# A change to a kernel

A Trainium2 kernel in raw Bass. Each change is traced through the code before it is run; then its result is given, and at the end why.

## The inputs

From the reference program:

~~~python
D_MODEL = 1024
BATCH = 1
SEQ = 128
DEPTH = 2
DEC_BATCH = 1
DEC_SEQ = 512
PAST_LEN = 128
GRID_W = 64
N_BRANCH = 3
BRANCH_W = D_MODEL // 2
HY_ORDER = 2
HY_WIDTH = BRANCH_W
HY_POS_BANDS = 16
HY_POS_DIM = 1 + 2 * HY_POS_BANDS
HY_FILT_HIDDEN = 64
HY_DECAY_TARGET = 1e-2
HY_FAST_DECAY = 0.3
HY_SLOW_DECAY = 1.5
NA_HEADS = 8
NA_HEAD_DIM = BRANCH_W // NA_HEADS
NA_WIN_ROWS = 8
NA_WIN_COLS = 16
DA_HEADS = 8
DA_HEAD_DIM = BRANCH_W // (2 * DA_HEADS)
DA_V_DIM = 2 * DA_HEAD_DIM
D_FF = -(-(8 * D_MODEL) // (3 * 256)) * 256
IN_W = 3 * HY_WIDTH + 3 * BRANCH_W + 3 * BRANCH_W + N_BRANCH * D_MODEL
ROPE_BASE = 10000.0
EPS = 1e-6
Q_BLOCK = 128
NEG_INF = -1e30
kernel_name = 'hybrid_diffusion_trunk_step'
~~~

The reference program's inputs, by name, type and shape:

~~~text
x_prompt: float32 [1, 128, 1024]
x_sample: float32 [1, 512, 1024]
cache_na_k: float32 [1, 2, 128, 8, 64]
cache_na_v: float32 [1, 2, 128, 8, 64]
cache_da_k: float32 [1, 2, 128, 8, 64]
cache_da_v: float32 [1, 2, 128, 8, 64]
c: float32 [1, 1024]
c_ctx: float32 [1024]
w_ada: float32 [2, 1024, 6144]
b_ada: float32 [2, 6144]
norm_mix: float32 [2, 1024]
norm_ffn: float32 [2, 1024]
w_in: float32 [2, 1024, 7680]
hy_conv_w: float32 [2, 3, 1536]
hy_conv_b: float32 [2, 1536]
hy_filt_w1: float32 [2, 33, 64]
hy_filt_b1: float32 [2, 64]
hy_filt_w2: float32 [2, 64, 64]
hy_filt_b2: float32 [2, 64]
hy_filt_w3: float32 [2, 64, 2048]
hy_filt_freq: float32 [2, 64]
hy_bias: float32 [2, 2, 512]
na_rpb: float32 [2, 8, 15, 31]
da_lambda: float32 [2, 4, 32]
da_subln: float32 [2, 64]
w_lift: float32 [2, 3, 512, 1024]
w_out: float32 [2, 1024, 1024]
w_ffn_in: float32 [2, 1024, 5632]
w_ffn_out: float32 [2, 2816, 1024]
norm_final: float32 [1024]
~~~

## The kernel

This version passes the check below. Parts that the changes do not touch are left out, as marked.

~~~python
import math
from contextlib import ExitStack
import numpy as np
import concourse.bass as bass
from concourse import mybir
F32 = mybir.dt.float32
F32R = mybir.dt.float32r
BF16 = mybir.dt.bfloat16
ALU = mybir.AluOpType
ACT = mybir.ActivationFunctionType
AX = mybir.AxisListType.X
DEPTH = 2
D = 1024
KD = D // 128
C = 128
L = 512
T = C + L
HALF = T // 2
# ... lines 19 to 21 left out
HEADS = 8
# ... lines 23 to 26 left out
KF = DFF // 128
KFH = KF // 2
# ... lines 29 to 32 left out
DA_SCALE = 32 ** -0.5
TW = T + 2
LAT0 = C + 1
N_UHY, N_NA, N_DA, N_MERGE, N_OUT = 12, 12, 12, 36, 8
N_FIN, N_FOUT = 2 * KFH, KFH
S_UHY = 0
S_NA = S_UHY + N_UHY
S_DA = S_NA + N_NA
S_MERGE = S_DA + N_DA
S_LAST = S_MERGE + 24
S_OUT = S_MERGE + N_MERGE
S_FFN = S_OUT + N_OUT
STRIPS = S_FFN + 2 * (N_FIN + N_FOUT)
# ... lines 46 to 56 left out
P_BADA, P_NMIX, P_NFFN, P_CW, P_CB, P_HB, P_END = 0, 48, 56, 64, 100, 112, 120
R_SUB, R_LAM, R_LI, R_END = 0, 64, 192, 194
W_LA, W_LB, W_CA, W_CB, W_EPS, W_M0, W_H0, W_END = 0, 1, 2, 3, 4, 5, 9, 11
def build(nc, a):
    ctx = ExitStack()
    with ctx:
# ... lines 63 to 65 left out
        def keep(name, shape, dt):
            size = int(np.prod(shape[1:])) * (2 if dt == BF16 else 4)
            t = nc.alloc_sbuf_tensor_at(name, list(shape), dt, offset=top[0])
            top[0] += -(-size // 32) * 32
            return t
# ... lines 71 to 73 left out
        whi = [keep(f"whi{i}", [128, KD, 128], F32R) for i in range(2)]
        wlo = [nc.alloc_sbuf_tensor_at(f"wlo{i}", [128, KD, 128], F32R, offset=off_raw + 4096 * i) for i in range(3)]
        ident = keep("ident", [128, 128], F32)
        identb = keep("identb", [128, 128], BF16)
        ones = keep("ones", [128, 128], F32)
# ... lines 79 to 81 left out
        wcol = keep("wcol", [128, W_END], F32)
        pars = keep("pars", [128, DEPTH, P_END], F32)
        reps = keep("reps", [128, DEPTH, R_END], F32)
        nfin = keep("nfin", [128, KD], F32)
        mod = keep("mod", [128, 48, 2], F32)
        amod = keep("amod", [128, 2, KD, 2], F32)
        mraw = keep("mraw", [128, 2 * N_ADA], F32)
        linvs = keep("linvs", [128, DEPTH, 16], F32)
        mx = keep("mx", [128, 4], F32)
        sums = keep("sums", [128, 2, 40], F32)
        rsum = keep("rsum", [128, 2, 40], F32)
        sum2, rsum2 = (t[:, :, :].rearrange("p a n -> p (a n)") for t in (sums, rsum))
# ... lines 94 to 99 stand in the diff
            off = base + int(round(kib * 1024))
            assert off % 4 == 0 and off + size <= nc.sbuf_usable_end, (name, off + size)
            return nc.alloc_sbuf_tensor_at(name, list(shape), dt, offset=off)
        hhi = at("hhi", 0, [128, KD, T], F32R)
        hlo = at("hlo", 20, [128, KD, T], F32R)
# ... lines 105 to 126 left out
        ada = [[at(f"ada{s}{i}", k + 4 * i, [128, D]) for i in range(ADA_SLOTS[s])]
               for s, k in enumerate((144.25, 140, 136.5))]
        cond = [at(f"cond{s}", k, [128, 2, D]) for s, k in enumerate((92, 81, 124.5))]
# ... lines 130 to 138 stand in the diff
        yhy_lo = at("yhy_lo", 40, [128, KB, T], F32R)
        zt = at("zt", 101.5, [128, NT, BW])
# ... lines 141 to 175 left out
        mghi = at("mghi", 111.5, [128, KD, T], F32R)
        mglo = at("mglo", 131.5, [128, KD, T], F32R)
        sig = [at(f"sig{i}", 91 + 2.5 * i, [128, T]) for i in range(2)]
        macc = at("macc", 96, [128, 2, T])
        ahi = at("ahi", 57.5, [128, KFH, T], F32R)
        alo = at("alo", 86, [128, KFH, T], F32R)
        silu = [at(f"silu{i}", 114.5 + 2.5 * i, [128, T]) for i in range(2)]
        gact = [at(f"gact{i}", 119.5 + 2.5 * i, [128, T]) for i in range(2)]
        xo = at("xo", 57.5, [128, KD, T])
        PS = ctx.enter_context(nc.psum_tensor("PS", [128, 8, 512], F32))
# ... lines 186 to 189 left out
        def pair(p):
            return PS[:, 2 * p:2 * p + 2, 0:HALF]
        def halves(ap):
            return ap.rearrange("p (h n) -> p h n", h=2)
# ... lines 194 to 199 left out
        s_xin = sem("x_in")
# ... lines 201 to 205 left out
        w_split = sem("strip_split")
        w_used = sem("strip_used")
# ... lines 208 to 210 left out
        s_out = sem("outputs_out")
# ... lines 212 to 220 left out
        s_spev = sem("spectrum_kept")
# ... lines 222 to 226 left out
        s_modr = sem("mod_ready")
        s_sq = sem("squares")
        s_ssa = sem("squares_added")
        s_ss = sem("square_sums")
        s_rt = sem("root")
        s_t = sem("normed")
        s_hi = sem("h_hi")
        s_h = sem("h_ready")
        s_u = sem("uhy_sum")
        s_uraw = sem("uhy_raw")
        s_uconv = sem("uhy_conv")
        s_zeo = sem("z_folded")
# ... lines 239 to 244 left out
        s_zb = sem("z_bias")
        s_zn = sem("z_next")
        s_yhi = sem("yhy_hi_done")
        s_yhy = sem("yhy_done")
        s_nq = sem("na_qk_sum")
        s_nqe = sem("na_qk_kept")
        s_nv = sem("na_v_sum")
# ... lines 252 to 263 left out
        s_dq = sem("da_qk_sum")
        s_dqe = sem("da_qk_raw")
        s_drope = sem("da_rope")
        s_dv = sem("da_v_sum")
        s_dve = sem("da_v_kept")
        s_dcache = sem("da_cache_in")
        s_lamv = sem("lambda_dots")
        s_lame = sem("lambda_exp")
# ... lines 272 to 279 left out
        s_dss = sem("da_square_sums")
        s_dsr = sem("da_root")
        s_don = sem("da_out_normed")
# ... lines 283 to 293 left out
        s_lused = sem("lift_used")
        s_gate = sem("gate_sum")
        s_sig = sem("gate_sigmoid")
        s_macc = sem("merged")
        s_mhi = sem("merged_hi")
        s_mg = sem("merged_done")
        s_o = sem("out_sum")
        s_x = sem("x_added")
        s_fi = sem("ffn_in_sum")
        s_silu = sem("ffn_silu")
        s_gact = sem("ffn_product")
        s_ahi = sem("ffn_hi")
        s_act = sem("ffn_act")
        s_f = sem("ffn_out_sum")
# ... lines 308 to 318 stand in the diff
        def steps_before(n):
            return min(5 * n, 40) + max(0, (312 * (min(n, 40) - 8)) // 32)
        def halves_in(steps):
            g, r = divmod(steps, 48)
            return 8 * g + (r // 8 if r < 32 else 4 + (r - 32) // 4)
        def nth(lay, s, n):
            return lay * per[s.num] + n
# ... lines 326 to 333 left out
        def _(sp):
# ... lines 335 to 342 left out
            for dst, src in ((pars[:, :, :], a["par"]), (reps[:, :, :], a["rep"]), (ident[:, :], a["ident"]),
                             (identb[:, :], a["identb"]), (maskb[:, :, :], a["maskb"]), (ropec[:, :], a["ropec"]),
                             (ropes[:, :], a["ropes"]), (nfin[:, :], a["nfin"])):
                sp.dma_start(dst, src).then_inc(s_const, 16)
            def ada_load(m):
                j = m % ADA_SLOTS[0]
                if m >= ADA_SLOTS[0]:
                    sp.wait_ge(ada_used[0], m - ADA_SLOTS[0] + 1)
                sp.dma_start(ada[0][j][:, :], a["w_ada"][0, m]).then_inc(ada_in[0][j], 16)
            def strip_load(n):
                if n >= 3:
                    sp.wait_ge(w_used, n - 1)
                sp.dma_start(wraw[n % 3][:, :, :].rearrange("p k n -> p (k n)"), a["w_strips"][n]).then_inc(w_in[n % 3], 16)
            for m in range(ADA_SLOTS[0]):
                ada_load(m)
            sp.dma_start(x[:, :, :], a["x_in"]).then_inc(s_xin, 16)
            for n in range(3):
                strip_load(n)
            for m in range(ADA_SLOTS[0], N_ADA1):
# ... lines 362 to 371 stand in the diff
                raw, hi, lo = (w[:, :, :].rearrange("p k n -> p (k n)") for w in (wraw[n % 3], whi[n % 2], wlo[n % 3]))
                if n in HI_ON_ACT:
# ... lines 374 to 380 stand in the diff
                nc.gpsimd.tensor_tensor(lo, raw, hi, ALU.subtract).then_inc(w_split, 1)
        @block.tensor
        def _(pe):
            def tiles_of(lay, idx, work, ready=None):
                n = lay * STRIPS + idx
# ... lines 386 to 393 stand in the diff
                            ins = pe.matmul(out[:, h, :], w[:, kt, :], mv[:, h * HALF:(h + 1) * HALF],
                                            start=start and m == 0, stop=stop and m == 2)
                            if t == m == h == 0:
# ... lines 397 to 402 stand in the diff
            def v_strips(lay, idx0, done):
                for s in range(4):
                    n = lay * STRIPS + idx0 + s
                    pe.wait_ge(w_split, n + 1)
                    for kk in range(2):
                        k = 2 * s + kk
                        wv = [w[:, 4 * kk:4 * kk + 4, :] for w in (whi[n % 2], wlo[n % 3])]
                        for i in range(NT):
                            for m, (hp, w) in enumerate(((hhi, wv[0]), (hhi, wv[1]), (hlo, wv[0]))):
                                ins = pe.matmul(PS[:, i, :], hp[:, k, i * 128:(i + 1) * 128], w,
                                                start=(k == 0 and m == 0), stop=(k == KD - 1 and m == 2))
# ... lines 414 to 425 stand in the diff
                    pe.wait_ge(s_fsin, lay + 1)
                for h in range(2):
                    ins = pe.matmul(PS[0:HID, 2 * lay + h, 0:HALF], w[:, :],
                                    src[0:w.shape[0], h * HALF:(h + 1) * HALF], start=True, stop=True)
# ... lines 430 to 453 left out
            def filter_spectra(lay, o, half):
                u = 2 * lay + o
                pe.wait_ge(s_heo, 2 * u + half + 1)
                for n in (range(N_A, 12) if half else range(N_A)):
# ... lines 458 to 463 left out
                    for r, i in enumerate(tiles):
                        if fc == 0:
                            w = {"A": cctab[:, :], "B": cstab[:, :], "alt": cstab[:, 0:1]}[kind]
                        else:
                            cols = slice((fc - 1) * 128, fc * 128) if kind != "alt" else slice(0, 1)
# ... lines 469 to 485 left out
            filter_spectra(0, 1, 1)
            filter_spectra(1, 0, 0)
# ... lines 488 to 505 stand in the diff
                        if i == 0:
                            if o == 0:
                                pe.wait_ge(s_uconv, nth(lay, s_uconv, 4))
                                pe.wait_ge(s_uraw, nth(lay, s_uraw, 12))
                            else:
                                pe.wait_ge(s_zn, nth(lay, s_zn, 4))
                        else:
                            pe.wait_ge(s_zeo, nth(lay, s_zeo, 4 * o + 4))
                        for c in range(KB):
                            src = uhy[:, c, 0:128] if i == 0 else \
# ... lines 516 to 720 left out
                for mp in range(4):
                    for m in range(2):
                        g = 2 * mp + m
                        if g >= 2:
                            pe.wait_ge(s_sig, nth(lay, s_sig, g - 1))
                        tiles_of(lay, S_LAST + 3 * mp + m, h_work(2 + m, s_gate))
                    if mp == 0:
                        pe.wait_ge(s_yda, nth(lay, s_yda, 5))
                    else:
                        pe.wait_ge(s_lused, nth(lay, s_lused, 2 * mp))
# ... lines 731 to 793 stand in the diff
                    act.wait_ge(ada_used[s], n - ADA_SLOTS[s] + 1)
                act.dma_start(ada[s][j][:, :], a["w_ada"][lm]).then_inc(ada_in[s][j], 16)
            for lay in range(DEPTH):
                for dst, src in ((fw1[lay][:, :], a["fw1"][lay]), (fw2[lay][:, :], a["fw2"][lay]),
                                 (fvec[lay][:, :], a["fvec"][lay])):
                    act.dma_start(dst, src).then_inc(s_fpar, 16)
# ... lines 800 to 810 left out
            def keep_spectrum(lay, o, n):
# ... lines 812 to 821 left out
                if kind == "alt":
                    act.drain()
                    st = hst[first % N_HST]
                    A(st[0:1, :], ps[0:1, :], ACT.Copy, scale=0.5 / (L if fc else C)).then_inc(s_spev, 1)
                    part = 2
                else:
# ... lines 828 to 833 left out
                    st = hst[first % N_HST]
# ... lines 835 to 838 left out
                    ins.then_inc(s_spev, 1)
                act.wait_ge(s_spev, g + 1)
                act.dma_start(spectra[lay, o, fc, :, part, :], st[:, :]).then_inc(s_spout[first % N_HST], 16)
            for lay in range(DEPTH):
                for o in range(2):
                    for n in range(12):
                        keep_spectrum(lay, o, n)
                        if lay == o == 1:
# ... lines 847 to 858 stand in the diff
            act.wait_ge(s_csd, 16)
# ... lines 860 to 879 stand in the diff
                        act.wait_ge(s_uconv, nth(lay, s_uconv, n - 1))
                    r = rawu[n % 2]
                    g = grid(r[:, LAT0 + 1:LAT0 + 1 + L])
                    p0, p1 = pair((n + 3) % 4)[:, 0, :], pair((n + 3) % 4)[:, 1, :]
                    A(r[:, 1:1 + C], p0[:, 0:C], ACT.Copy)
                    A(g[:, 0], rows_of(p0[:, C:C + 128]), ACT.Copy)
                    A(g[:, 1, 0:4], rows_of(p0[:, C + 128:HALF]), ACT.Copy)
                    A(g[:, 1, 4:8], rows_of(p1[:, 0:64]), ACT.Copy)
                    A(g[:, 2:4], p1[:, 64:HALF].rearrange("p (b r c) -> p b r c", b=2, c=BLK),
                      ACT.Copy).then_inc(s_uraw, 1)
                for o in range(2):
# ... lines 891 to 904 left out
                    for c in range(KB):
# ... lines 906 to 909 left out
                        A(ztmp[c % 2][:, 0:T + 1], uhy[:, c, 0:T + 1], ACT.Copy,
                          scale=pars[:, lay, P_HB + 4 * o + c:P_HB + 4 * o + c + 1]).then_inc(s_zb, 1)
# ... lines 912 to 998 left out
                def early_sigmoid(e):
# ... lines 1000 to 1002 left out
                    m, cols = r // 2, slice(r % 2 * HALF, (r % 2 + 1) * HALF)
# ... lines 1004 to 1013 left out
                for n in range(41):
# ... lines 1015 to 1020 left out
                    ready = halves_in(steps_before(n) + 2 * (steps_before(n + 1) - steps_before(n)) // 3)
# ... lines 1022 to 1025 left out
                A(ssq[:, :], ssq[:, :], ACT.Sqrt, bias=wcol[:, W_EPS:W_EPS + 1],
                  scale=1.0 / 64).then_inc(s_dsr, 1)
# ... lines 1028 to 1033 left out
                for qb in range(NT):
                    act.wait_ge(s_doT, nth(lay, s_doT, qb + 1))
                    A(yda_hi[:, :, qb * 128:(qb + 1) * 128], PS[:, qb % 2, :].rearrange("p (c n) -> p c n", c=KB),
                      ACT.Copy).then_inc(s_dyhi, 1)
                early_out(3)
                for i in range(4):
                    for m in range(2):
                        g = i * 2 + m
                        act.wait_ge(s_gate, nth(lay, s_gate, g + 1))
                        if g >= 2:
                            act.wait_ge(s_lused, nth(lay, s_lused, g - 1))
                        A(halves(sig[m][:, :]), pair(2 + m), ACT.Sigmoid).then_inc(s_sig, 1)
                    for m in range(2):
                        act.wait_ge(s_macc, nth(lay, s_macc, i * 2 + m + 1))
                        A(mghi[:, 2 * i + m, :], macc[:, m, :], ACT.Copy).then_inc(s_mhi, 1)
                    if i < 3:
# ... lines 1050 to 1063 stand in the diff
                        act.wait_ge(s_fi, nth(lay, s_fi, c + 1))
                        if c >= 2:
                            act.wait_ge(s_gact, nth(lay, s_gact, c - 1))
                        A(halves(silu[j % 2][:, :]), pair(2 * (j % 2)), ACT.Silu).then_inc(s_silu, 1)
                        act.wait_ge(s_gact, nth(lay, s_gact, c + 1))
                        A(ahi[:, j, :], gact[j % 2][:, :], ACT.Copy).then_inc(s_ahi, 1)
                        for k in range(2 * c + 8, 2 * c + 10) if f else range(c + 3, c + 4):
                            if c and k < len(late):
                                ada_load(2, LATE0[lay] + k, late[k])
                    if f == 0:
# ... lines 1074 to 1105 stand in the diff
                for c in range(2):
                    dve.drain()
                    ins = V.tensor_tensor_reduce(adap[s][:, :], ada[s][j][:, :], cond[s][:, c, :], 1.0, 0.0,
                                                 ALU.mult, ALU.add, mraw[:, 2 * m + c:2 * m + c + 1])
                ins.then_inc(ada_used[s], 1)
            def modulation(lay, m0, m1):
                dve.drain()
                V.tensor_tensor(mod[:, m0:m1, :], mraw[:, 2 * m0:2 * m1].rearrange("p (m s) -> p m s", s=2),
# ... lines 1114 to 1116 left out
            def norm_scale(lay, w):
                g = pars[:, lay, P_NMIX + 8 * w:P_NMIX + 8 * w + 8].unsqueeze(2).broadcast_to([128, KD, 2])
                V.scalar_tensor_tensor(amod[:, w], mod[:, 24 * w + 8:24 * w + 16, :], 1.0, g,
                                       ALU.add, ALU.mult).then_inc(s_modr, 1)
# ... lines 1121 to 1200 left out
                ada_dot(0, m, m)
            dve.wait_ge(s_const, 16 * 8)
# ... lines 1203 to 1214 stand in the diff
                    V.tensor_tensor(zeo[:, c, 0, :], lo, hi, ALU.add)
                    V.tensor_tensor(zeo[:, c, 1, :], lo, hi, ALU.subtract).then_inc(s_zeo, 1)
                for n in range(12):
                    dve.wait_ge(s_uraw, nth(lay, s_uraw, n + 1))
                    r, u = rawu[n % 2], uhy[:, n, 0:T + 1]
                    V.tensor_scalar(u, r[:, 1:T + 2], par[:, P_CW + 12 + n:P_CW + 13 + n],
                                    par[:, P_CB + n:P_CB + n + 1], ALU.mult, ALU.add)
# ... lines 1222 to 1224 left out
                    V.scalar_tensor_tensor(u, r[:, 2:T + 3], par[:, P_CW + 24 + n:P_CW + 25 + n], u,
                                           ALU.mult, ALU.add).then_inc(s_uconv, 1)
                    if n < 4:
                        fold(n)
                for o in range(2):
# ... lines 1230 to 1241 left out
                    for c in range(KB):
# ... lines 1243 to 1247 left out
                        lo, hi = t[:, LAT0:LAT0 + 256], t[:, LAT0 + 511:LAT0 + 255:-1]
# ... lines 1249 to 1389 left out
                for n in range(41):
# ... lines 1391 to 1396 left out
                    ready = halves_in(steps_before(n) + 2 * (steps_before(n + 1) - steps_before(n)) // 3)
# ... lines 1398 to 1418 left out
                for qb in range(NT):
                    dve.wait_ge(s_dyhi, nth(lay, s_dyhi, qb + 1))
                    cols = slice(qb * 128, (qb + 1) * 128)
                    V.tensor_tensor(yda_lo[:, :, cols], PS[:, qb % 2, :].rearrange("p (c n) -> p c n", c=KB),
                                    yda_hi[:, :, cols], ALU.subtract).then_inc(s_yda, 1)
                for i in range(4):
                    for m in range(2):
                        g = i * 2 + m
                        dve.wait_ge(s_lift, nth(lay, s_lift, g + 1))
                        dve.wait_ge(s_sig, nth(lay, s_sig, g + 1))
                        dve.wait_ge(s_back, nth(lay, s_back, 16 * (i + 1)))
                        V.tensor_tensor(halves(sig[m][:, :]), halves(sig[m][:, :]), pair(m), ALU.mult)
                        dve.drain()
                        V.tensor_tensor(macc[:, m, :], macc[:, m, :], sig[m][:, :], ALU.add).then_inc(s_lused, 1)
                        dve.drain().then_inc(s_macc, 1)
                    for m in range(2):
# ... lines 1435 to 1454 stand in the diff
                    if done == 0:
                        dve.wait_ge(s_cond[1], 16 * (lay + 1))
                    ada_dot(2, LATE0[lay] + done, m)
                    if done == KD - 1:
                        modulation(lay, N_ADA2, N_ADA)
                    if done == len(late) - 1 > KD:
# ... lines 1461 to 1463 left out
                for f in range(2):
                    for j in range(KFH):
# ... lines 1466 to 1468 left out
                        V.tensor_tensor(halves(gact[j % 2][:, :]), halves(silu[j % 2][:, :]), pair(2 * (j % 2) + 1),
                                        ALU.mult).then_inc(s_gact, 1)
                        dve.wait_ge(s_ahi, nth(lay, s_ahi, c + 1))
                        V.tensor_tensor(alo[:, j, :], gact[j % 2][:, :], ahi[:, j, :],
                                        ALU.subtract).then_inc(s_act, 1)
                        for _ in range(1 + f):
# ... lines 1475 to 1481 stand in the diff
                            for _ in range(2):
                                if done < len(late):
                                    late_dot()
# ... lines 1485 to 1502 stand in the diff
    for bits in (10, 10):
        scale = 2.0 ** (bits - math.ceil(math.log2(rest)))
        part = math.floor(rest * scale) / scale
        parts.append(part)
# ... lines 1507 to 1590 left out
    def cols(w, c0, k=KD):
# ... lines 1592 to 1661 left out
~~~

## The check

Each version is built for the chip and then run in the instruction-level simulator with its race detector on. The run must end, and the outputs must be finite and agree with the reference within bounds. A version can fail by a data race, a semaphore race, a deadlock, NaN or inf, wrong values, a read of memory that it has not written, or a refusal by the build. The simulator fills memory that was never written with NaN and refuses most reads of bytes that still belong to an earlier tile. The race detector takes semaphore waits and drains, with what follows from them, as order. Queue order serves between TensorE's matmuls and transposes, except in the row-tile case below; on another engine it does not order a compute instruction's write after an earlier compute instruction's read, whatever the distance. It also counts as data races, when nothing orders them, two engines on one PSUM bank and 32-partition quadrant, reads included; two matmuls from different row tiles of one tiling mode into one bank and quadrant; and two Pool instructions in which different Q7 cores both read or both write the same 16 partitions, the cores being counted from each operand's start partition. A wait on an engine's compute instruction covers its earlier compute instructions. Most reads of SBUF or PSUM bytes last written under another tensor's name are refused, padding included.

## Change 1, to the kernel above

~~~diff
--- before.py
+++ after.py
@@ -94,6 +94,7 @@
         coef = keep("coef", [128, 4], F32)
         lamt = keep("lamt", [128, 72], F32)
         ssq = keep("ssq", [128, 40], F32)
+        early = keep("early", [128, 1], F32)
         base = top[0]
         def at(name, kib, shape, dt=F32):
             size = int(np.prod(shape[1:])) * (2 if dt == BF16 else 4)
@@ -130,9 +131,8 @@
         adap = [at(f"adap{s}", k, [128, D]) for s, k in enumerate((130.5, 97, 132.5))]
         csig = at("csig", 40, [128, 2, D])
         sq = [at(f"sq{i}", 40 + 2.5 * i, [128, T]) for i in range(2)]
-        hf = [at(f"hf{i}", 40 + 2.5 * i, [128, T]) for i in range(2)]
         rstd = at("rstd", 45, [128, T])
-        tn = [at(f"tn{i}", 47.5 + 2.5 * i, [128, T]) for i in range(2)]
+        tn = [at(f"tn{i}", 47.5 + 2.5 * i, [128, T]) for i in range(3)]
         ssum = at("ssum", 47.5, [128, T])
         uhy = at("uhy", 40, [128, 12, TW])
         zeo = at("zeo", 92, [128, KB, 2, L // 2])
@@ -308,11 +308,11 @@
         s_xf = sem("x_ffn_added")
         s_xo = sem("y_normed")
         per = {s.num: n for n, sems in (
-            (1, (s_nv, s_dv, s_lamv, s_lame, s_dss, s_dsr, s_don)), (2, (s_modr, s_ss, s_rt)),
+            (1, (s_nv, s_dv, s_lamv, s_lame, s_dss, s_dsr, s_don)), (2, (s_modr,)), (4, (s_ss, s_rt)), (9, (s_o, s_x)), (17, (s_f, s_xf)), (18, (s_sq, s_ssa)),
             (4, (s_yhi, s_yhy)), (5, (s_nve, s_no, s_noT, s_nyhi, s_yna, s_dve, s_doT, s_dyhi, s_yda)),
-            (8, (s_zeo, s_zb, s_zn, s_nq, s_nqe, s_dq, s_dqe, s_drope, s_macc, s_mhi, s_mg, s_o, s_x)),
+            (8, (s_zeo, s_zb, s_zn, s_nq, s_nqe, s_dq, s_dqe, s_drope, s_macc, s_mhi, s_mg)),
             (10, (s_ztm, s_zt, s_z, s_y, s_inv)), (12, (s_u, s_uraw, s_uconv)),
-            (16, (s_sq, s_ssa, s_t, s_hi, s_h, s_f, s_xf)),
+            (32, (s_t, s_hi, s_h)),
             (22, (s_fi, s_silu, s_gact, s_ahi, s_act)), (32, (s_hgate, s_hsig, s_hlift, s_hlused)), (8, (s_lift, s_lused, s_gate, s_sig)), (32, (s_dcache,)),
             (40, (s_ns, s_nm, s_np, s_nt, s_npt, s_npv, s_ds, s_dm, s_dp, s_da, s_dt, s_dpt, s_dpv, s_do)),
             (48, (s_ncache,)), (64, (s_ko,)), (80, s_hld), (112, (s_tab,)), (64, (s_spill, s_back))) for s in sems}
@@ -362,10 +362,13 @@
                 ada_load(m)
             for n in range(3, DEPTH * STRIPS):
                 strip_load(n)
-            for k in range(KD):
-                sp.wait_ge(s_xo, k + 1)
-                sp.dma_start(a["y"][:, k, :], xo[:, k, :]).then_inc(s_out, 16)
-            sp.wait_ge(s_out, 16 * KD)
+            for k in (0, 4):
+                sp.wait_ge(s_xo, k + 4)
+                sp.dma_start(a["y"][:, k:k + 4, 0:HALF], xo[:, k:k + 4, 0:HALF]).then_inc(s_out, 16)
+            for k in range(0, KD, 2):
+                sp.wait_ge(s_xo, KD + k + 2)
+                sp.dma_start(a["y"][:, k:k + 2, HALF:T], xo[:, k:k + 2, HALF:T]).then_inc(s_out, 16)
+            sp.wait_ge(s_out, 16 * 6)
         @block.gpsimd
         def _(pool):
             for n in range(DEPTH * STRIPS):
@@ -374,7 +377,12 @@
                     pool.wait_ge(w_hi, n - HI_ON_ACT.start + 1)
                 else:
                     pool.wait_ge(w_in[n % 3], 16 * (n // 3 + 1))
-                    if n >= 2:
+                    lay, idx = divmod(n, STRIPS)
+                    if idx == S_FFN + 1:
+                        pool.wait_ge(s_o, nth(lay, s_o, 9))
+                    elif idx == S_UHY + 1 and lay:
+                        pool.wait_ge(s_f, nth(lay - 1, s_f, 17))
+                    elif n >= 2:
                         pool.wait_ge(w_used, n)
                     nc.gpsimd.tensor_scalar(hi, raw, 1.0, None, ALU.mult)
                     pool.drain()
@@ -386,8 +394,8 @@
                 wh, wl = whi[n % 2], wlo[n % 3]
                 pe.wait_ge(w_split, n + 1)
                 for t, (kt, hi, lo, p, start, stop, done) in enumerate(work):
-                    if ready is not None:
-                        pe.wait_ge(s_h, ready + kt + 1)
+                    if ready is not None and ready(t) is not None:
+                        pe.wait_ge(*ready(t))
                     out = pair(p)
                     for m, (w, mv) in enumerate(((wh, hi), (wh, lo), (wl, hi))):
                         for h in range(2):
@@ -397,6 +405,39 @@
                                 ins.then_inc(w_used, 1)
                     if done is not None:
                         ins.then_inc(done, 1)
+            def half_tile(n, kt, hi, lo, p, h, start, stop, used=False, done=None):
+                for m, (w, mv) in enumerate(((whi[n % 2], hi), (whi[n % 2], lo), (wlo[n % 3], hi))):
+                    ins = pe.matmul(pair(p)[:, h, :], w[:, kt, :], mv[:, h * HALF:(h + 1) * HALF],
+                                    start=start and m == 0, stop=stop and m == 2)
+                    if used and m == 0:
+                        ins.then_inc(w_used, 1)
+                if done is not None:
+                    ins.then_inc(done, 1)
+            def last_tile(work, nrm, done, waits):
+                for h in range(2):
+                    for k, (n, kt, hi, lo) in enumerate(work):
+                        if (h, k) in waits:
+                            pe.wait_ge(*waits[h, k])
+                        half_tile(n, kt, hi, lo, 3, h, k == 0, k == len(work) - 1,
+                                  used=(h == 1 and n != work[k - 1][0]) if k else (h == 0 and n == work[-1][0]),
+                                  done=done if k == len(work) - 1 else None)
+                        if h and k == len(work) // 2:
+                            norm_sums(nrm, 0)
+            def first_strips(lay, idx, pairs, done, nrm, between):
+                n = lay * STRIPS + idx
+                order = [(0, u, i - 2 * u) for i in range(KD + 2) for u in range(2) if 0 <= i - 2 * u < KD]
+                order += [(1, u, k) for u in range(2) for k in range(KD)]
+                for h, u, k in order:
+                    if k == 0 and h == 0:
+                        pe.wait_ge(w_split, n + u + 1)
+                        if u == 1 and between is not None:
+                            pe.wait_ge(*between)
+                    if u == 0:
+                        pe.wait_ge(s_h, 16 * nrm + 8 * h + k + 1)
+                    half_tile(n + u, k, hhi[:, k, :], hlo[:, k, :], pairs[u], h, k == 0, k == KD - 1,
+                              used=k == 0 and h == u, done=done[u] if h and k == KD - 1 else None)
+                    if nrm and (h, u, k) == (0, 0, 0):
+                        norm_sums(nrm, 1)
             def h_work(p, done):
                 return [(k, hhi[:, k, :], hlo[:, k, :], p, k == 0, k == KD - 1,
                          done if k == KD - 1 else None) for k in range(KD)]
@@ -414,12 +455,10 @@
                                 if kk == i == m == 0:
                                     ins.then_inc(w_used, 1)
                 ins.then_inc(done, 1)
-            def norm_sums(nrm):
-                pe.wait_ge(s_ssa, 8 * nrm + 8)
-                for h in range(2):
-                    ins = pe.matmul(pair(2)[:, h, :], ones[:, :], ssum[:, h * HALF:(h + 1) * HALF],
-                                    start=True, stop=True)
-                ins.then_inc(s_ss, 1)
+            def norm_sums(nrm, h):
+                pe.wait_ge(s_ssa, 9 * nrm + 8 + h)
+                pe.matmul(pair(2)[:, h, :], ones[:, :], ssum[:, h * HALF:(h + 1) * HALF],
+                          start=True, stop=True).then_inc(s_ss, 1)
             def mlp(lay, n):
                 w, src = (fw1[lay], feats) if n == 0 else (fw2[lay], farg[lay])
                 if n:
@@ -488,18 +527,16 @@
             filter_norm(1)
             filter_spectra(1, 0, 1)
             filter_spectra(1, 1, 0)
-            norm_sums(0)
+            norm_sums(0, 0)
+            norm_sums(0, 1)
             filter_spectra(1, 1, 1)
             pe.wait_ge(s_const, 16 * 8)
             for lay in range(DEPTH):
-                if lay:
-                    norm_sums(2 * lay)
-                for n in range(N_UHY):
+                first_strips(lay, S_UHY, (3, 0), (s_u, s_u), 2 * lay, (s_spev, 24 * DEPTH) if lay == 0 else None)
+                for n in range(2, N_UHY):
                     if n >= 4:
                         pe.wait_ge(s_uraw, nth(lay, s_uraw, n - 3))
-                    elif n == 1 and lay == 0:
-                        pe.wait_ge(s_spev, 24 * DEPTH)
-                    tiles_of(lay, S_UHY + n, h_work((n + 3) % 4, s_u), nth(lay, s_h, 0) if n == 0 else None)
+                    tiles_of(lay, S_UHY + n, h_work((n + 3) % 4, s_u))
                 pe.wait_ge(s_tab, nth(lay, s_tab, 16 * 7))
                 for o in range(2):
                     for i in range(NT):
@@ -731,63 +768,83 @@
                     tiles_of(lay, S_LAST + 3 * mp + 2, [
                         (4 * m + k, yda_hi[:, k, :], yda_lo[:, k, :], m, k == 0, k == KB - 1,
                          s_lift if k == KB - 1 else None) for m in range(2) for k in range(KB)])
-                pe.wait_ge(s_mg, nth(lay, s_mg, 8))
-                pe.wait_ge(s_sig, nth(lay, s_sig, 8))
-                for m in range(KD):
+                pe.wait_ge(s_lused, nth(lay, s_lused, 7))
+                for m in range(KD - 1):
+                    if m == 2:
+                        pe.wait_ge(s_sig, nth(lay, s_sig, 8))
                     if m >= 4:
                         pe.wait_ge(s_x, nth(lay, s_x, m - 3))
                     tiles_of(lay, S_OUT + m, [
                         (k, mghi[:, k, :], mglo[:, k, :], m % 4, k == 0, k == KD - 1,
-                         s_o if k == KD - 1 else None) for k in range(KD)])
-                norm_sums(2 * lay + 1)
+                         s_o if k == KD - 1 else None) for k in range(KD)],
+                        (lambda t: (s_mg, nth(lay, s_mg, t + 1))) if m == 0 else None)
+                n = lay * STRIPS + S_OUT + KD - 1
+                pe.wait_ge(w_split, n + 1)
+                pe.wait_ge(s_x, nth(lay, s_x, 4))
+                last_tile([(n, k, mghi[:, k, :], mglo[:, k, :]) for k in range(KD)], 2 * lay + 1, s_o, {})
                 for f in range(2):
                     s0 = S_FFN + f * (N_FIN + N_FOUT)
-                    if f:
-                        pe.wait_ge(s_xf, nth(lay, s_xf, 8))
-                    for j in range(KFH):
+                    if f == 0:
+                        first_strips(lay, s0, (0, 1), (None, s_fi), 2 * lay + 1, None)
+                    for j in range(1 - f, KFH):
                         c = f * KFH + j
                         if c >= 2:
                             pe.wait_ge(s_gact, nth(lay, s_gact, c - 1))
+                        if f and j < 2:
+                            pe.wait_ge(s_xf, nth(lay, s_xf, 6 + 2 * j))
                         for u in range(2):
-                            tiles_of(lay, s0 + 2 * j + u, h_work(2 * (j % 2) + u, s_fi if u else None),
-                                     nth(lay, s_h, 8) if c == u == 0 else None)
-                    pe.wait_ge(s_act, nth(lay, s_act, (f + 1) * KFH))
+                            tiles_of(lay, s0 + 2 * j + u, h_work(2 * (j % 2) + u, s_fi if u else None))
                     s1 = s0 + N_FIN
+                    pe.wait_ge(s_gact, nth(lay, s_gact, (f + 1) * KFH))
+                    mine = [(st, kt) + divmod(st * KD + kt, KFH) for st in range(N_FOUT) for kt in range(KD)]
                     for st in range(N_FOUT):
                         work = []
-                        for kt in range(KD):
-                            m, k = divmod(st * KD + kt, KFH)
-                            work.append((kt, ahi[:, k, :], alo[:, k, :], m % 4, k == 0, k == KFH - 1,
-                                         s_f if k == KFH - 1 else None))
+                        for _, kt, m, k in mine[st * KD:st * KD + KD]:
+                            if f == 0 or m < KD - 1:
+                                work.append((kt, ahi[:, k, :], alo[:, k, :], m % 4, k == 0, k == KFH - 1,
+                                             s_f if k == KFH - 1 else None))
                         for m in range(4, KD):
                             if (m * KFH) // KD == st:
                                 pe.wait_ge(s_xf, nth(lay, s_xf, f * 8 + m - 3))
-                        tiles_of(lay, s1 + st, work)
-            norm_sums(2 * DEPTH)
+                        if work:
+                            tiles_of(lay, s1 + st, work, lambda t: (s_act, nth(
+                                lay, s_act, f * KFH + st * KD + t + 1)) if st * KD + t < KFH else None)
+                    if f:
+                        work = [(lay * STRIPS + s1 + st, kt, ahi[:, k, :], alo[:, k, :])
+                                for st, kt, m, k in mine if m == KD - 1]
+                        new = [k for k in range(1, KFH) if work[k][0] != work[k - 1][0]][0]
+                        last_tile(work, 2 * lay + 2, s_f, {(0, new): (w_split, work[new][0] + 1)})
+            norm_sums(2 * DEPTH, 1)
         @block.scalar
         def _(act):
             A = nc.scalar.activation
-            def norm_squares(nrm, ks, xwait):
-                for k in ks:
-                    act.wait_ge(xwait[0], xwait[1] + (0 if xwait[0] is s_xin else k))
-                    if k >= 2:
-                        act.wait_ge(s_ssa, 8 * nrm + k - 1)
-                    A(sq[k % 2][:, :], x[:, k, :], ACT.Square).then_inc(s_sq, 1)
-            def norm_root(nrm):
-                act.wait_ge(s_ss, nrm + 1)
-                A(halves(rstd[:, :]), pair(2), ACT.Sqrt, bias=wcol[:, W_EPS:W_EPS + 1],
+            def norm_square(nrm, i, ready):
+                k, cols = (i, slice(0, T)) if i < KD - 1 else (KD - 1, slice((i - 7) * HALF, (i - 6) * HALF))
+                act.wait_ge(*ready)
+                if i >= 2:
+                    act.wait_ge(s_ssa, 9 * nrm + min(i - 1, 6))
+                A(sq[k % 2][:, cols], x[:, k, cols], ACT.Square).then_inc(s_sq, 1)
+            def norm_root(nrm, h):
+                act.wait_ge(s_ss, 2 * nrm + h + 1)
+                A(rstd[:, h * HALF:(h + 1) * HALF], pair(2)[:, h, :], ACT.Sqrt, bias=wcol[:, W_EPS:W_EPS + 1],
                   scale=1.0 / D).then_inc(s_rt, 1)
-            def norm_apply(nrm, ks):
-                which, shift = nrm % 2, 24 * (nrm % 2)
-                for k in ks:
-                    act.wait_ge(s_t, 8 * nrm + k + 1)
-                    if k >= 2:
-                        act.wait_ge(s_h, 8 * nrm + k - 1)
-                    for sgm, cols in enumerate((slice(0, C), slice(C, T))):
-                        A(hf[k % 2][:, cols], tn[k % 2][:, cols], ACT.Identity,
-                          bias=mod[:, shift + k, sgm:sgm + 1], scale=amod[:, which, k, sgm:sgm + 1])
-                    act.drain()
-                    A(hhi[:, k, :], hf[k % 2][:, :], ACT.Copy).then_inc(s_hi, 1)
+            def norm_high(nrm, i):
+                k, shift = i % KD, 24 * (nrm % 2)
+                act.wait_ge(s_t, 16 * nrm + i + 1)
+                for sgm, cols in SEGMENTS[i // KD]:
+                    ins = A(hhi[:, k, cols], tn[k % 3][:, cols], ACT.Identity, bias=mod[:, shift + k, sgm:sgm + 1])
+                ins.then_inc(s_hi, 1)
+            def norm_high_all(nrm, x_sem, x0):
+                A(early[:, :], wcol[:, W_EPS:W_EPS + 1], ACT.Sqrt)
+                for i in range(KD):
+                    norm_square(nrm, i, (x_sem, x0 + i + 1))
+                norm_root(nrm, 0)
+                norm_square(nrm, KD, (x_sem, x0 + KD + 1))
+                act.wait_ge(s_modr, nrm + 1)
+                for i in range(16):
+                    norm_high(nrm, i)
+                    if i == 2:
+                        norm_root(nrm, 1)
             def ada_load(s, n, lm):
                 j = n % ADA_SLOTS[s]
                 if n >= ADA_SLOTS[s]:
@@ -847,12 +904,15 @@
                             if n < 4:
                                 if n == 0:
                                     act.wait_ge(s_l1, DEPTH)
-                                norm_squares(0, (2 * n, 2 * n + 1), (s_xin, 16))
+                                for i in range(2 * n, 2 * n + 2 + n // 3):
+                                    norm_square(0, i, (s_xin, 16))
                             if n == N_A:
-                                norm_root(0)
+                                norm_root(0, 0)
+                                norm_root(0, 1)
                                 act.wait_ge(s_modr, 1)
                             if n > N_A:
-                                norm_apply(0, (2 * (n - N_A) - 2, 2 * (n - N_A) - 1))
+                                for i in range(4 * (n - N_A) - 4, 4 * (n - N_A)):
+                                    norm_high(0, i)
             for i in range(N_HST):
                 act.wait_ge(s_spout[i], 16 * 12 * 2 * DEPTH // N_HST)
             act.wait_ge(s_sp, 24 * DEPTH)
@@ -860,20 +920,16 @@
             act.wait_ge(s_const, 16 * 8)
             for lay in range(DEPTH):
                 if lay:
-                    norm_squares(2 * lay, range(KD), (s_xf, nth(lay - 1, s_xf, 9)))
+                    norm_high_all(2 * lay, s_xf, nth(lay - 1, s_xf, 8))
                     act.wait_ge(ada_used[2], LATE0[1])
                 for dst, src in ((fcos[:, :, :], a["fcos"]), (fsin[:, :, :], a["fsin"]),
                                  (icos[:, :, :], a["icos"]), (isin[:, :, :], a["isin"]), (cctab[:, :], a["cctab"]),
                                  (cstab[:, :], a["cstab"]), (csinv[:, :], a["csinv"])):
                     act.dma_start(dst, src).then_inc(s_tab, 16)
-                if lay:
-                    norm_root(2 * lay)
-                    act.wait_ge(s_modr, nth(lay, s_modr, 1))
-                    norm_apply(2 * lay, range(KD))
                 for b in range(2):
                     for col in (0, LAT0, LAT0 + 1 + L):
                         nc.scalar.activation(rawu[b][:, col:col + 1], ones[:, 0:1], ACT.Copy, scale=0.0)
-                act.wait_ge(s_h, nth(lay, s_h, 8))
+                act.wait_ge(s_h, nth(lay, s_h, 16))
                 for n in range(12):
                     act.wait_ge(s_u, nth(lay, s_u, n + 1))
                     if n >= 2:
@@ -1050,14 +1106,11 @@
                         act.wait_ge(s_mg, nth(lay, s_mg, 2 * i + 2))
                         act.wait_ge(s_spill, nth(lay, s_spill, 16 * 4))
                         act.dma_start(macc[:, :, :], part[i + 1]).then_inc(s_back, 16)
-                norm_squares(2 * lay + 1, range(KD), (s_x, nth(lay, s_x, 1)))
+                norm_high_all(2 * lay + 1, s_x, nth(lay, s_x, 0))
                 late = LATE[lay]
                 act.dma_start(cond[2][:, :, :], conds).then_inc(s_cond[1], 16)
                 for k in range(ADA_SLOTS[2]):
                     ada_load(2, LATE0[lay] + k, late[k])
-                norm_root(2 * lay + 1)
-                act.wait_ge(s_modr, nth(lay, s_modr, 2))
-                norm_apply(2 * lay + 1, range(KD))
                 for f in range(2):
                     for j in range(KFH):
                         c = f * KFH + j
@@ -1074,32 +1127,51 @@
                         for k in range(KFH + 3, KFH + 3 + 2 * KD):
                             if k < len(late):
                                 ada_load(2, LATE0[lay] + k, late[k])
-            norm_squares(2 * DEPTH, range(KD), (s_xf, nth(DEPTH - 1, s_xf, 9)))
-            norm_root(2 * DEPTH)
+            A(early[:, :], wcol[:, W_EPS:W_EPS + 1], ACT.Sqrt)
+            for i in range(KD):
+                norm_square(2 * DEPTH, i, (s_xf, nth(DEPTH - 1, s_xf, 9 + i)))
+            norm_root(2 * DEPTH, 0)
+            norm_square(2 * DEPTH, KD, (s_xf, nth(DEPTH - 1, s_xf, 17)))
+            norm_root(2 * DEPTH, 1)
         @block.vector
         def _(dve):
             V = nc.vector
-            def add_squares(nrm, k):
-                dve.wait_ge(s_sq, 8 * nrm + k + 1)
+            def add_squares(nrm, i):
+                k, cols = (i, slice(0, T)) if i < KD - 1 else (KD - 1, slice((i - 7) * HALF, (i - 6) * HALF))
+                dve.wait_ge(s_sq, 9 * nrm + i + 1)
                 dve.drain()
                 if k == 1:
                     V.tensor_tensor(ssum[:, :], sq[0][:, :], sq[1][:, :], ALU.add).then_inc(s_ssa, 2)
                 else:
-                    V.tensor_tensor(ssum[:, :], ssum[:, :], sq[k % 2][:, :], ALU.add).then_inc(s_ssa, 1)
-            def norm_apply(nrm):
-                dve.wait_ge(s_rt, nrm + 1)
-                V.reciprocal(rstd[:, :], rstd[:, :])
+                    V.tensor_tensor(ssum[:, cols], ssum[:, cols], sq[k % 2][:, cols], ALU.add).then_inc(s_ssa, 1)
+            def norm_recip(nrm, h):
+                dve.wait_ge(s_rt, 2 * nrm + h + 1)
+                cols = slice(h * HALF, (h + 1) * HALF)
+                V.reciprocal(rstd[:, cols], rstd[:, cols])
                 dve.drain()
-                def low(k):
-                    dve.wait_ge(s_hi, 8 * nrm + k + 1)
-                    V.tensor_tensor(hlo[:, k, :], hf[k % 2][:, :], hhi[:, k, :], ALU.subtract).then_inc(s_h, 1)
-                for k in range(KD):
-                    if k >= 2:
-                        dve.wait_ge(s_hi, 8 * nrm + k - 1)
-                    V.tensor_tensor(tn[k % 2][:, :], x[:, k, :], rstd[:, :], ALU.mult).then_inc(s_t, 1)
-                    if k >= 1:
-                        low(k - 1)
-                low(KD - 1)
+            def norm_scaled(nrm, i):
+                k = i % KD
+                if k >= 3:
+                    dve.wait_ge(s_h, 16 * nrm + i - 2)
+                for sgm, cols in SEGMENTS[i // KD]:
+                    ins = V.scalar_tensor_tensor(tn[k % 3][:, cols], x[:, k, cols], amod[:, nrm % 2, k, sgm:sgm + 1],
+                                                 rstd[:, cols], ALU.mult, ALU.mult)
+                ins.then_inc(s_t, 1)
+            def norm_low(nrm, i):
+                k, shift = i % KD, 24 * (nrm % 2)
+                dve.wait_ge(s_hi, 16 * nrm + i + 1)
+                for sgm, cols in SEGMENTS[i // KD]:
+                    ins = V.scalar_tensor_tensor(hlo[:, k, cols], tn[k % 3][:, cols], mod[:, shift + k, sgm:sgm + 1],
+                                                 hhi[:, k, cols], ALU.add, ALU.subtract)
+                ins.then_inc(s_h, 1)
+            def norm_apply(nrm, h, after_two=None):
+                for i in range(8 * h, 8 * h + 8):
+                    norm_scaled(nrm, i)
+                    if i == 8 * h + 1 and after_two is not None:
+                        add_squares(nrm, after_two)
+                    if i > 8 * h:
+                        norm_low(nrm, i - 1)
+                norm_low(nrm, 8 * h + 7)
             def ada_dot(s, n, m):
                 j = n % ADA_SLOTS[s]
                 dve.wait_ge(ada_in[s][j], 16 * (n // ADA_SLOTS[s] + 1))
@@ -1203,12 +1275,16 @@
             modulation(0, 0, N_ADA1)
             norm_scale(0, 0)
             even_odd(1, 1, 1)
-            for k in range(1, KD):
+            for k in range(1, KD + 1):
                 add_squares(0, k)
             filter_linv(1)
             for lay in range(DEPTH):
                 par, linv, rep = pars[:, lay], linvs[:, lay], reps[:, lay]
-                norm_apply(2 * lay)
+                if lay == 0:
+                    for h in range(2):
+                        norm_recip(0, h)
+                    for h in range(2):
+                        norm_apply(0, h)
                 def fold(c):
                     dve.drain()
                     lo, hi = uhy[:, c, LAT0:LAT0 + 256], uhy[:, c, LAT0 + 511:LAT0 + 255:-1]
@@ -1435,20 +1511,30 @@
                         dve.wait_ge(s_mhi, nth(lay, s_mhi, i * 2 + m + 1))
                         V.tensor_tensor(mglo[:, 2 * i + m, :], macc[:, m, :], mghi[:, 2 * i + m, :],
                                         ALU.subtract).then_inc(s_mg, 1)
-                def add_to_x(m, p, gate, done):
-                    p0, p1 = PS[:, 2 * p, :], PS[:, 2 * p + 1, :]
-                    for src, cols, sgm in ((p0[:, 0:C], slice(0, C), 0), (p0[:, C:HALF], slice(C, HALF), 1),
-                                           (p1[:, 0:HALF], slice(HALF, T), 1)):
-                        ins = V.scalar_tensor_tensor(x[:, m, cols], src, mod[:, gate + m, sgm:sgm + 1],
-                                                     x[:, m, cols], ALU.mult, ALU.add)
+                def add_to_x(m, p, gate, done, hs=(0, 1)):
+                    for h in hs:
+                        for sgm, cols in SEGMENTS[h]:
+                            ins = V.scalar_tensor_tensor(
+                                x[:, m, cols], PS[:, 2 * p + h, cols.start - h * HALF:cols.stop - h * HALF],
+                                mod[:, gate + m, sgm:sgm + 1], x[:, m, cols], ALU.mult, ALU.add)
                     ins.then_inc(done, 1)
-                for m in range(KD):
+                def last_add(nrm, gate, summed, n, done):
+                    add_squares(nrm, KD - 2)
+                    dve.wait_ge(summed, n)
+                    add_to_x(KD - 1, 3, gate, done, (0,))
+                    add_squares(nrm, KD - 1)
+                    norm_recip(nrm, 0)
+                    dve.wait_ge(summed, n + 1)
+                    add_to_x(KD - 1, 3, gate, done, (1,))
+                for m in range(KD - 1):
                     dve.wait_ge(s_o, nth(lay, s_o, m + 1))
                     add_to_x(m, m % 4, 16, s_x)
                     if m >= 2:
                         add_squares(2 * lay + 1, m - 1)
-                add_squares(2 * lay + 1, KD - 1)
-                norm_apply(2 * lay + 1)
+                last_add(2 * lay + 1, 16, s_o, nth(lay, s_o, 8), s_x)
+                norm_apply(2 * lay + 1, 0, KD)
+                norm_recip(2 * lay + 1, 1)
+                norm_apply(2 * lay + 1, 1)
                 late, done = LATE[lay], 0
                 def late_dot():
                     lm, m = late[done]
@@ -1475,7 +1561,7 @@
                             if done < len(late):
                                 late_dot()
                                 done += 1
-                    for m in range(KD):
+                    for m in range(KD - f):
                         dve.wait_ge(s_f, nth(lay, s_f, f * 8 + m + 1))
                         add_to_x(m, m % 4, 40, s_xf)
                         if f == 0:
@@ -1485,18 +1571,25 @@
                                     done += 1
                         elif m >= 2:
                             add_squares(2 * lay + 2, m - 1)
-                add_squares(2 * lay + 2, KD - 1)
-            dve.wait_ge(s_rt, 2 * DEPTH + 1)
-            V.reciprocal(rstd[:, :], rstd[:, :])
-            dve.drain()
-            for k in range(KD):
-                V.scalar_tensor_tensor(xo[:, k, :], x[:, k, :], nfin[:, k:k + 1], rstd[:, :],
-                                       ALU.mult, ALU.mult).then_inc(s_xo, 1)
+                last_add(2 * lay + 2, 40, s_f, nth(lay, s_f, 16), s_xf)
+                if lay < DEPTH - 1:
+                    norm_apply(2 * lay + 2, 0, KD)
+                    norm_recip(2 * lay + 2, 1)
+                    norm_apply(2 * lay + 2, 1)
+            add_squares(2 * DEPTH, KD)
+            for h in range(2):
+                if h:
+                    norm_recip(2 * DEPTH, h)
+                cols = slice(h * HALF, (h + 1) * HALF)
+                for k in range(KD):
+                    V.scalar_tensor_tensor(xo[:, k, cols], x[:, k, cols], nfin[:, k:k + 1], rstd[:, cols],
+                                           ALU.mult, ALU.mult).then_inc(s_xo, 1)
 SPECTRA = (("A", 0), ("alt", 0), ("A", 1), ("alt", 1), ("A", 2), ("A", 3), ("A", 4),
            ("B", 0), ("B", 1), ("B", 2), ("B", 3), ("B", 4))
 N_A = 7
 N_HST = 6
 Z_BANK, CTX_BANK = (6, 4), 5
+SEGMENTS = (((0, slice(0, C)), (1, slice(C, HALF))), ((1, slice(HALF, T)),))
 MAGIC = 1.5 * 2.0 ** 23
 def _two_pi_parts():
     rest, parts = 2 * math.pi, []
~~~

### Trace

**Step 1. The hunks in order.**
- `early` [128,1] is kept, which moves `base` by 32 bytes.
- `hf` goes. `tn` has three slots at 47.5, 50 and 52.5 KiB, and `ssum` still sits at 47.5.
- `per`: `s_ss`/`s_rt` 4, `s_o`/`s_x` 9, `s_f`/`s_xf` 17, `s_sq`/`s_ssa` 18, `s_t`/`s_hi`/`s_h` 32 a layer.
- sync stores `y` in six DMAs by column half.
- Pool waits on `s_o` 9 or `s_f` 17 for two strips instead of `w_used`.
- PE: `ready(t)`, `half_tile`, `last_tile`, `first_strips`, `norm_sums` per half; waits move around OUT and FFN.
- Act: half-wise square, root and `hhi`; `norm_high_all`; DMA issues move later.
- DVE: half-wise squares, reciprocal, `tn`, `hlo`, `add_to_x`, `last_add`; `SEGMENTS` is new.

**Step 2. Square counts.** Does each wait meet its own increment? T=640, HALF=320. Index i=0..6 is a full tile; i=7 and i=8 are the halves of x[7]. `s_sq` gains 9 a norm. `s_ssa` gains 2 at i=1, then 1 for each of i=2..8, so 9. At i=2 Act waits for 1, which only the jump to 2 meets, after sq[0] was read. At i=4 it waits for 3, given by add 2. At i=7 and 8 it waits for 6, given by add 5, the last reader of sq[1]. For norm 0, `range(2 * n, 2 * n + 2 + n // 3)` gives 6, 7, 8 at n=3. `norm_sums` waits for 8 and 9, the two halves. The counts close.

**Step 3. x counts.** `s_x`: m=0..6 give 7 and `last_add` gives 2, so 9. `s_xf`: f=0 gives 8, f=1 gives 7+2, so 17. Square i waits x0+i+1: i=7 waits for the first half of x[7], i=8 for the second. The next norm starts from `nth(lay - 1, s_xf, 8)`, and the final one uses 9+i up to 17. `s_o` 8/9 and `s_f` 16/17 match the two `done` increments of `last_tile`.

**Step 4. `ssum` under `tn[0]`.** Can `tn[0]` be written while `ssum` is live? norm_scaled(0) writes only columns 0:320 of tn[0], after norm_recip(0) waited on `s_rt`, hence on `s_ss`, so PE has read ssum's first half. `after_two` then adds square 8 into columns 320:640, different bytes, still under the name ssum. norm_scaled(8) writes those only after norm_recip(1), hence after the second matmul read them. Byte ownership holds.

**Step 5. `tn` rotation.** At i=3 DVE waits `s_h` 16*nrm+1, norm_low(0), already issued at i=1. At i=11 it waits for 9, norm_low(8). That also covers Act's read, through `s_hi`. norm_low reads tn written on the same engine, but `s_hi` follows `s_t`, so there is order beyond the queue. `rstd` is drained after the reciprocal; `amod` and `mod` were written before drains in `add_squares` or `norm_recip`. The earlier holder of 52.5–55 KiB is partly in left-out lines; uhy later covers these bytes, and its write waits `s_uraw`, behind `s_u` and all of `s_h`.

**Step 6. Does the handshake deadlock?** Norm 1: PE in `last_tile` at h=1, k=4 waits `s_ssa` 9+8. DVE gets there after `s_o` 8 (h=0 done), add, Act square 7, add_squares(7). Then root 0, and norm_recip(0). PE finishes h=1, `s_o` 9; DVE adds the second half; Act squares i=8. DVE does scaled 0, 1, add_squares(8), then low(0) after `s_hi`. PE runs (0,0,0) on `s_h` 17, then norm_sums(1,1). Act, after norm_high(2), waits `s_ss` 4; norm_high(2) needs only scaled(2), which follows low(0). No cycle. Norm 0 issues norm_high in groups of four at n=8..11 and its roots are already done; scaled(3) needs only low(0).

**Step 7. PSUM banks.** Pair 3 is banks 6 and 7: DVE reads bank 6 while PE writes bank 7. Root 0 reads bank 4; the second sum writes bank 5. Was pair 2 free? add_to_x(6) precedes add_squares(7) on DVE, so `s_ssa` covers it. FFN's pairs 0 and 1 held m=4 and 5, read before any `s_h` of norm 1. UHY of layer 1 uses 3 and 0, likewise; layer 0 keeps the `s_spev` wait before pair 0. OUT starts with `s_lused` 7: g=6 has left pair 0. Pair 1 needs g=7, and m=0's last trip waits `s_mg` 8, behind it. Pairs 2 and 3 wait `s_sig` 8 at m=2. In f=1, j=0 waits `s_xf` 6 (m=4, 5 read) and j=1 waits 8. OUT of the FFN waits `s_gact` for all four pairs, and `s_act` k+1 per tile for k<11.

**Step 8. Strip reuse.** `w_used` n+1 must mean that strip n-1 is finished. In `first_strips` strip n+1 increments at (h=1,u=1,k=0), after all 16 half tiles of strip n. For the last FFN tile KFH=11: m=7 is flat 77..87, three entries in strip 9 and eight in strip 10. `new`=3. Strip 9 was counted in its tiles_of with five entries; strip 10's work is empty there and counts at h=1,k=3, after strip 9's last use. `w_split` for it is waited at (0,3). For OUT one strip counts at h=0,k=0. Each strip counts once.

**Step 9. Pool's new waits.** S_FFN+1 overwrites whi last used by S_OUT+7; `s_o` 9 is on that tile's last matmul, so all its reads are done. Layer 1's S_UHY+1 follows `s_f` 17, the end of strip 10. The raw slot is still guarded by `strip_load` and `w_in`. PE needs neither strip before those increments, so no hang.

**Step 10. Values and output.** tn = x·amod·rstd, hhi = round(tn+shift), hlo = tn+shift−hhi: the old result in another order. `SEGMENTS` covers 0:128 and 128:320 with 320:640, and PS columns subtract h·320. DVE operands are SBUF, or one PSUM input, with [128,1] scalars, all legal. xo first halves give `s_xo` 1..8, second 9..16; stores wait 4, 8, 10, 12, 14, 16, and 96 is six DMAs. xo overwrites ahi after `s_f` 17. `early` is written by Act and read by nobody; its repeated writes have semaphore chains between them. The space total cannot be formed; growth is 32 bytes.

**Step 11. Late DMAs.** `cond[2]` and ada loads over mghi/mglo now follow all of norm_high, further behind PE's last reads. The table loads likewise move later and PE still waits `s_tab`.

**Step 12. Weighing.** No fault was found in the printed lines. The riskiest new access is add_squares(KD) into ssum's upper half beside tn[0]'s lower half; the column slices and norm_recip(1)'s `s_rt` wait close it. Left over are the unseen neighbours of tn[2] in the layer-0 spectra phase. The forecast is a pass.

Verdict before the run: it passes the check (chance of passing: 80 in 100).

### Result

The version passed the check. It also gave the right result on a Trainium2 chip.

## Why change 1 passed

A near version failed with a data race:

~~~text
RaceCondition: Single-core race (core 0)
WRITE(tn0_131) without proper synchronization with prior op READ(tn0_131) which is DVE instruction #283, but this WRITE is only synchronized with DVE instructions through #280.
Prior Instruction I-22980 : DVE TensorScalarPtr wait:S[h_hi]>=1 out=[dt.float32r@hlo_80_set:[[5120, 128], [1, 128]]] in=[dt.float32@tn0_131_set:[[640, 128], [1, 128]], dt.float32@mod_68_set:[[96, 128], [1, 1]], dt.float32r@hhi_79_set:[[5120, 128], [1, 128]]] op0=AluOpType.add reverse0=False op1=AluOpType.subtract reverse1=False apply_transpose=False is_tensor_scalar_addr=False is_scalar_tensor_tensor=True is_tensor_tensor_scan=False negate_second_output=False 
[cut]
~~~

From that version to this one (the hunks that bear on the fault; one other is left out):

~~~diff
--- before.py
+++ after.py
@@ -133,5 +133,5 @@
         sq = [at(f"sq{i}", 40 + 2.5 * i, [128, T]) for i in range(2)]
         rstd = at("rstd", 45, [128, T])
-        tn = [at(f"tn{i}", 47.5 + 2.5 * i, [128, T]) for i in range(2)]
+        tn = [at(f"tn{i}", 47.5 + 2.5 * i, [128, T]) for i in range(3)]
         ssum = at("ssum", 47.5, [128, T])
         uhy = at("uhy", 40, [128, 12, TW])
@@ -833,5 +833,5 @@
                 act.wait_ge(s_t, 16 * nrm + i + 1)
                 for sgm, cols in SEGMENTS[i // KD]:
-                    ins = A(hhi[:, k, cols], tn[k % 2][:, cols], ACT.Identity, bias=mod[:, shift + k, sgm:sgm + 1])
+                    ins = A(hhi[:, k, cols], tn[k % 3][:, cols], ACT.Identity, bias=mod[:, shift + k, sgm:sgm + 1])
                 ins.then_inc(s_hi, 1)
             def norm_high_all(nrm, x_sem, x0):
@@ -1152,6 +1152,8 @@
             def norm_scaled(nrm, i):
                 k = i % KD
+                if k >= 3:
+                    dve.wait_ge(s_h, 16 * nrm + i - 2)
                 for sgm, cols in SEGMENTS[i // KD]:
-                    ins = V.scalar_tensor_tensor(tn[k % 2][:, cols], x[:, k, cols], amod[:, nrm % 2, k, sgm:sgm + 1],
+                    ins = V.scalar_tensor_tensor(tn[k % 3][:, cols], x[:, k, cols], amod[:, nrm % 2, k, sgm:sgm + 1],
                                                  rstd[:, cols], ALU.mult, ALU.mult)
                 ins.then_inc(s_t, 1)
@@ -1160,5 +1162,5 @@
                 dve.wait_ge(s_hi, 16 * nrm + i + 1)
                 for sgm, cols in SEGMENTS[i // KD]:
-                    ins = V.scalar_tensor_tensor(hlo[:, k, cols], tn[k % 2][:, cols], mod[:, shift + k, sgm:sgm + 1],
+                    ins = V.scalar_tensor_tensor(hlo[:, k, cols], tn[k % 3][:, cols], mod[:, shift + k, sgm:sgm + 1],
                                                  hhi[:, k, cols], ALU.add, ALU.subtract)
                 ins.then_inc(s_h, 1)
~~~

The easiest place to break is the reuse of `tn`. `norm_scaled` writes a slot that `norm_low` read earlier on the same DVE queue. The check's statement says that queue order there "does not order a compute instruction's write after an earlier compute instruction's read, whatever the distance", so a wait or an explicit drain is needed.

`dve.wait_ge(s_h, 16 * nrm + i - 2)` supplies the wait. With `tn[k % 3]`, scaled(3) rewrites tn[0]; its wait is 16*nrm+1, the increment on low(0)'s last instruction, which covers both segments. In the second half, i=11 waits 16*nrm+9, low(8). Trips i=8..10 need no wait against the first half's `tn` reads and writes, because they write columns 320:640 only.

The near version had two slots and no wait. Its message names a READ of `tn0_131` by DVE #283, waiting `S[h_hi]>=1` and writing 128 columns of `hlo`: the first segment of low(0) in norm 0. The writer is not printed; likely it is scaled(2), which used `tn[k % 2]` and comes right after low(0). The third slot lets scaled(2) go on without a semaphore wait on low(0). Two slots with a wait were not run.

The Trainium skill (VectorE) has the next op start only once the pipe empties, except that an op that is not held starts earlier, and it measures a stale same-engine read-after-write; it gives no measurement of this write-after-read. The near version on a chip: not run.

The trace in hindsight. The forecast was right. Step 5 decided it: it found the `s_h` wait and matched 16*nrm+1 to low(0), and low(8) at i=11. It did not spell out why i=8..10 go without a wait in `norm_scaled`; the first half's `tn` reads and writes leave their columns 320:640 untouched, and `ssum` under `tn[0]` is step 4's matter.

Step 6 is false in "scaled(3) needs only low(0)": on the DVE queue it also stands behind low(1), which needs `s_hi` 2, hence norm_high(1). No cycle follows, since norm_high(1) precedes norm_high(3) in the group of four.

Step 5 left open the earlier holder of 52.5–55 KiB, in left-out lines; the pass settles that doubt for the check.

To carry over. When a loop on VectorE rewrites a rotating buffer that an earlier instruction of the same engine read, look for a semaphore wait or drain that covers that exact read, and recount its value for each half of the loop; more slots alone give the race detector no order.
